# A change to a kernel

A Trainium2 kernel in raw Bass. Each change is traced through the code before it is run; then its result is given, and at the end why.

## The inputs

From the reference program:

~~~python
D_MODEL = 1024
BATCH = 1
SEQ = 1024
DEPTH = 1
DEC_BATCH = 8
DEC_SEQ = 1
PAST_LEN = 2048
PAGE_SIZE = 128
HEAD_DIM = 64
N_HEADS_SB = 8
SB_WIDTH = N_HEADS_SB * HEAD_DIM
SB_BLOCK = 128
SB_BIAS_INIT = -6.0
DIL_CONFIGS = ((128, 1), (512, 4), (2048, 16))
N_DIL_GROUPS = len(DIL_CONFIGS)
HEADS_PER_GROUP = 4
DIL_GROUP_WIDTH = HEADS_PER_GROUP * HEAD_DIM
DIL_WIDTH = N_DIL_GROUPS * DIL_GROUP_WIDTH
IN_SPLITS = (SB_WIDTH,) * 3 + (DIL_WIDTH,) * 3 + (D_MODEL,) * 2
IN_WIDTH = sum(IN_SPLITS)
ROPE_THETA = 10000.0
RMS_EPS = 1e-6
N_EXPERTS = 64
N_EXPERT_GROUPS = 8
TOPK_GROUPS = 4
TOP_K = 8
D_EXPERT = 256
D_SHARED = 256
ROUTED_SCALE = 2.5
MOE_BLOCK_PROMPT = 128
MOE_BLOCK_SAMPLE = 8
kernel_name = 'hybrid_stickbreak_dilated_moe_step'
F32 = jnp.float32
_drawn_inputs = setup_inputs
def setup_inputs(seed: int = 0) -> dict:
    key = jax.random.key(seed)
    ks = iter(jax.random.split(key, 32))
    def nrm(shape, scale=1.0):
        return jax.random.normal(next(ks), shape, jnp.float32) * scale
    def gain(shape):
        return 1.0 + nrm(shape, 0.02)
    n_pages = PAST_LEN // PAGE_SIZE
    n_used = DEC_BATCH * n_pages
    n_pool = n_used + max(1, n_used // 4)
    inp = {}
    inp['x_prompt'] = nrm((BATCH, SEQ, D_MODEL))
    inp['x_sample'] = nrm((DEC_BATCH, DEC_SEQ, D_MODEL))
    inp['cache_sb_kv'] = nrm((DEPTH, n_pool, PAGE_SIZE, 2, N_HEADS_SB, HEAD_DIM))
    inp['page_table'] = jax.random.permutation(next(ks), n_pool)[:n_used].reshape(DEC_BATCH, n_pages).astype(jnp.int32)
    for g, (win, _) in enumerate(DIL_CONFIGS):
        inp['cache_win%d_kv' % g] = nrm((DEPTH, DEC_BATCH, min(win, PAST_LEN), 2, HEADS_PER_GROUP, HEAD_DIM))
    inp['norm1_g'] = gain((DEPTH, D_MODEL))
    inp['w_in'] = nrm((DEPTH, D_MODEL, IN_WIDTH), D_MODEL ** -0.5)
    inp['qn_g'] = gain((DEPTH, HEAD_DIM))
    inp['kn_g'] = gain((DEPTH, HEAD_DIM))
    inp['sb_bias'] = SB_BIAS_INIT + nrm((DEPTH, N_HEADS_SB), 0.1)
    inp['w_br_a'] = nrm((DEPTH, SB_WIDTH, D_MODEL), SB_WIDTH ** -0.5)
    inp['w_br_b'] = nrm((DEPTH, DIL_GROUP_WIDTH, D_MODEL), DIL_GROUP_WIDTH ** -0.5)
    inp['w_out'] = nrm((DEPTH, D_MODEL, D_MODEL), D_MODEL ** -0.5)
    inp['norm2_g'] = gain((DEPTH, D_MODEL))
    inp['w_router'] = nrm((DEPTH, D_MODEL, N_EXPERTS), D_MODEL ** -0.5)
    inp['router_bias'] = nrm((DEPTH, N_EXPERTS), 0.01)
    inp['w_e_gate'] = nrm((DEPTH, N_EXPERTS, D_MODEL, D_EXPERT), D_MODEL ** -0.5)
    inp['w_e_up'] = nrm((DEPTH, N_EXPERTS, D_MODEL, D_EXPERT), D_MODEL ** -0.5)
    inp['w_e_down'] = nrm((DEPTH, N_EXPERTS, D_EXPERT, D_MODEL), D_EXPERT ** -0.5)
    inp['w_s_gate'] = nrm((DEPTH, D_MODEL, D_SHARED), D_MODEL ** -0.5)
    inp['w_s_up'] = nrm((DEPTH, D_MODEL, D_SHARED), D_MODEL ** -0.5)
    inp['w_s_down'] = nrm((DEPTH, D_SHARED, D_MODEL), D_SHARED ** -0.5)
    return inp
def setup_inputs(seed=0):
    import zlib
    import numpy as np
    out = dict(_drawn_inputs(seed))
    spreads = {}
    factors = {'qn_g': 3.554, 'kn_g': 3.178}
    for name, (base, spread) in spreads.items():
        noise = np.random.default_rng([zlib.crc32(name.encode()), seed]).standard_normal(out[name].shape)
        drawn = base * np.exp(spread * noise) if base else spread * noise
        out[name] = __import__('jax').numpy.asarray(drawn.astype(out[name].dtype))
    for name, factor in factors.items():
        out[name] = (out[name] * factor).astype(out[name].dtype)
    return out
~~~

## The kernel

This version passes the check below. Parts that the changes do not touch are left out, as marked.

~~~python
import math
from contextlib import ExitStack
import numpy as np
import concourse.bass as bass
from concourse import mybir
ALU = mybir.AluOpType
ACT = mybir.ActivationFunctionType
F32 = mybir.dt.float32
F32R = mybir.dt.float32r
I32 = mybir.dt.int32
AX_X = mybir.AxisListType.X
P = 128
D = 1024
S = 1024
NS = 8
T = S + NS
NT = S // P + 1
# ... lines 18 to 35 left out
DE = 256
BLK = 160
QT = 4
TAIL = BLK - P
UNITS = BLK // TAIL
# ... lines 41 to 46 left out
GATE_H0 = KC * S + SBW
GATE_W0 = GATE_H0 + KC * S + SBW
# ... lines 49 to 84 left out
STEP = [min(d, S // P) for d in DIL]
def by_residue(ap, g):
    return ap.rearrange("p (r l) -> p r l", r=STEP[g])
def build(nc, a, o):
# ... lines 89 to 93 left out
    scratch = dict(
        ht=dram("ht_scratch", [P, KC * T]),
        samp=dram("samp_scratch", [NS, 3 * SBW + 3 * DW]),
        dv=dram("dv_scratch", [S, DW]),
# ... lines 98 to 106 left out
    with ExitStack() as ctx:
# ... lines 108 to 117 left out
        with ExitStack() as attention:
            turned = attention.enter_context(nc.sbuf_tensor("turned", [P, 20, S], F32))
# ... lines 120 to 131 left out
def phase_project(nc, a, o, sc, ident, turned):
# ... lines 133 to 154 left out
    with ExitStack() as ctx:
# ... lines 156 to 187 left out
        pH = ctx.enter_context(nc.psum_tensor("pH", [P, D], F32))
# ... lines 189 to 206 left out
        hT_psum = sem("hT_psum")
# ... lines 208 to 243 left out
        def stores(i):
# ... lines 245 to 252 left out
            if n >= 3:
                for half in range(items[i]["w"] // GW):
# ... lines 255 to 262 left out
                    w0 = r0 - (S - min(WIN[g], S))
# ... lines 264 to 268 left out
        with nc.Block() as block:
# ... lines 270 to 348 left out
            def _(act):
# ... lines 350 to 369 left out
                def take_hT(t):
                    m = rows_of(t)
                    act.wait_ge(hT_psum, t + 1)
# ... lines 373 to 375 left out
                    act.activation(rawT(t), pH[:, :].rearrange("p (c t) -> p c t", t=P)[:, :, :m], ACT.Copy).then_inc(raw_ready, 1)
# ... lines 377 to 439 left out
            def _(dve):
# ... lines 441 to 445 left out
                def scale_x(t):
# ... lines 447 to 450 left out
                    if t >= 2:
                        dve.wait_ge(hT_psum, t - 1)
# ... lines 453 to 529 left out
            def _(pe):
                def turn_h(t):
# ... lines 532 to 536 left out
                    for c in range(KC):
                        last = pe.transpose(pH[:, c * P:c * P + m], hv[:, c, :], ident[:m, :m])
                    last.then_inc(hT_psum, 1)
# ... lines 540 to 586 left out
def phase_stick(nc, a, o, sc, ident, turned, oT, odT):
# ... lines 588 to 591 left out
    for hp in range(SBH // 2):
        for c in range(S // QC):
# ... lines 594 to 611 left out
    M0 = S // P // 2
# ... lines 613 to 623 left out
    with ExitStack() as ctx:
        sb = lambda name, shape, dt=F32: ctx.enter_context(nc.sbuf_tensor(name, shape, dt))
        sem = sc["semaphore"]
        v = sb("v_rows", [P, S // P, SBW])
# ... lines 628 to 630 left out
        before = sb("before", [P, P])
# ... lines 632 to 704 left out
        with nc.Block() as block:
# ... lines 706 to 736 left out
            def _(dve):
# ... lines 738 to 834 left out
                dve.tensor_copy(oT[:, :, S:T], s_cols).then_inc(s_out_copied, 1)
# ... lines 836 to 948 left out
            def _(pe):
# ... lines 950 to 952 left out
                for i in range(-1, TICKS):
                    j = i - 3
                    if 0 <= j < NI:
# ... lines 956 to 962 left out
                        n = it["hp"] * (S // QC) + it["c"]
# ... lines 964 to 1036 left out
def phase_windows(nc, a, o, sc, ident, turned, odT):
    HALF = S // P // 2
# ... lines 1039 to 1069 left out
    with ExitStack() as ctx:
# ... lines 1071 to 1152 left out
        with nc.Block() as block:
            @block.sync
            def _(sp):
# ... lines 1156 to 1158 left out
                for i in range(NI + 4):
# ... lines 1160 to 1173 left out
                    if j >= 0:
                        it = items[j]
                        sp.wait_ge(packed_ready, j + 1)
                        sp.dma_start(token_rows(sc["od"][it["g"], :S, :], it, it["b"]), packed[:, j % PR, :]).then_inc(packed_out[j % PR], 16)
# ... lines 1178 to 1182 left out
                    if i == PACK[1] + 1:
                        sp.wait_ge(s_packed_ready, 1)
                        for g in range(NG):
                            sp.dma_start(sc["od"][g, S:T, :], s_packed[:, g, :]).then_inc(s_packed_out, 16)
# ... lines 1187 to 1600 left out
def phase_out_route(nc, a, o, sc, ident, turned, expert_row, slot_info):
    NC = T // 3
    NF = DE // P
    NGU = 3 * NF
# ... lines 1605 to 1608 left out
    QW = D // QT
# ... lines 1610 to 1620 left out
    hid = late[:, at:at + NF * T].rearrange("p (f t) -> p f t", f=NF)
    at += NF * T
# ... lines 1623 to 1629 left out
    wd = spare[:, D:D + NF * D].rearrange("p (f n) -> p f n", f=NF)
    at = D + NF * D
# ... lines 1632 to 1637 left out
    by_unit = sc["table"].rearrange("(u p) a -> u (p a)", p=TAIL)
    assert UNITS * TAIL == BLK and (UNITS - 1) * TAIL == P
    assert T * TOPK // (P + 1) * TURN <= NBLK and (T * TOPK + E * (BLK - 1)) // BLK <= NBLK
    with ExitStack() as ctx:
# ... lines 1642 to 1662 left out
        before = sb("before_r", [P, P])
        ones = sb("ones_r", [P, P])
        earlier = sb("earlier", [P, EG, EG])
# ... lines 1666 to 1757 left out
        with nc.Block() as block:
# ... lines 1759 to 1806 left out
            def _(pool):
# ... lines 1808 to 1822 left out
                for q in range(UNITS):
                    pool.indirect_dma_start(table[:, 2 * q * TAIL:2 * (q + 1) * TAIL], None, by_unit,
# ... lines 1825 to 1837 left out
            def _(pe):
# ... lines 1839 to 1846 left out
                def decode_chunk(c):
                    for q in range(QT):
                        last = pe.matmul(pY[32 * q:32 * q + NS, 0, :QW], mixT[:, c, S:T], wo[c][:, q * QW:(q + 1) * QW],
# ... lines 1850 to 1896 left out
                def gate_up(i):
                    n, f = divmod(i, NF)
# ... lines 1899 to 1934 left out
                for t in range(NT):
# ... lines 1936 to 1938 left out
                    for k in range(2):
                        for f in range(NF):
                            last = pe.matmul(pY[:m, t % 2, k * 512:(k + 1) * 512], hid[:, f, t * P:t * P + m], wd[:, f, k * 512:(k + 1) * 512],
                                             start=(f == 0), stop=(f == NF - 1))
# ... lines 1943 to 2000 left out
            def _(dve):
# ... lines 2002 to 2058 left out
                def count_blocks():
# ... lines 2060 to 2066 left out
                    for j in range(CAP):
                        chain(dve.scalar_tensor_tensor(longs, count[:, :], float(j * TAIL), longs, ALU.is_gt, ALU.add))
# ... lines 2069 to 2099 left out
                def hidden(i):
                    n, f = divmod(i, NF)
# ... lines 2102 to 2125 left out
                for b in range(NT + 4):
# ... lines 2127 to 2132 left out
                    if b < NT:
# ... lines 2134 to 2136 left out
                        xt = x[:m, b % 2, :]
                        if b:
                            last = dve.tensor_tensor(xt, pY[:m, b % 2, :], xt, ALU.add)
                        else:
                            for q in range(QT):
                                last = dve.tensor_tensor(x[:NS, 0, q * QW:(q + 1) * QW], pY[32 * q:32 * q + NS, 0, :QW],
                                                         x[:NS, 0, q * QW:(q + 1) * QW], ALU.add)
                        last.then_inc(x1_ready, 1)
                        dve.wait_ge(x1_ready, b + 1)
                        dve.wait_ge(rms_ready, b + 1)
                        chain(dve.reciprocal(rstd[:m, b:b + 1], rms[:m, b:b + 1]))
                        dve.scalar_tensor_tensor(h2[:m, b % 2, :].rearrange("p (c q) -> p q c", c=KC), by_chunk(xt), rstd[:m, b:b + 1],
                                                 by_chunk(gain[:m, :]), ALU.mult, ALU.mult).then_inc(h2_ready, 1)
                        if 2 <= b + 1 < NP:
                            low_mix(b + 1)
                hidden(2)
                count_blocks()
                for i in range(3, NGU - 1):
                    hidden(i)
                dve.wait_ge(table_in, 16 * UNITS)
                chain(dve.tensor_copy(tablef, table_pair[:, :, 0]))
                for q in range(QT):
                    dve.tensor_copy(tail_weight[:, q * (BLK - P):(q + 1) * (BLK - P)], slot_weight[:, P:])
                    last = dve.tensor_scalar(tail_rows[:, q * (BLK - P):(q + 1) * (BLK - P)], tablef[:, P:], float(QT), float(q), ALU.mult, ALU.add)
                last.then_inc(tablef_ready, 1)
                dve.wait_ge(eb_psum, 1)
                dve.tensor_copy(expert_row[0:1, :NBLK], pR[0:1, :NBLK]).then_inc(row_ready, 1)
                hidden(NGU - 1)
                dve.wait_ge(table_psum, 1)
                dve.tensor_copy(slot_info[:, :, 0], pT[:, :NBLK]).then_inc(slots_ready, 1)
                dve.tensor_copy(slot_info[:, :, 1], pT[:, P:P + NBLK]).then_inc(slots_ready, 1)
                dve.tensor_copy(slot_info[:, :, 2].bitcast(F32), pT[:, 2 * P:2 * P + NBLK]).then_inc(slots_ready, 1)
                dve.tensor_copy(slot_info[:, :, 3].bitcast(F32), pT[:, 3 * P:3 * P + NBLK]).then_inc(slots_ready, 1)
                for t in range(NT):
                    m = rows_of(t)
                    dve.wait_ge(shared_ready, t + 1)
                    if t == 0:
                        dve.wait_ge(xs_in, 16 * NT)
                    if t >= 2:
                        dve.wait_ge(x2_out[t % 2], 16 * (t // 2))
                    dve.tensor_tensor(x2[:m, t % 2, :], pY[:m, t % 2, :], x1_row(t), ALU.add).then_inc(x2_ready, 1)
                dve.wait_ge(slots_ready, 4)
                dve.wait_ge(row_ready, 2)
def phase_experts(nc, a, o, sc, ident, turned, expert_row, slot_info):
    U = TURN
    NF = DE // P
    LONG, SHORT = 0, 1
    QW = D // QT
    JC = KC // QT
    LAG = 2
    FQ = DE // QT
    assert QT * TAIL == P
    h2_quarters = sc["h2"].rearrange("t (q n) -> (t q) n", q=QT)
    x2_quarters = sc["x2"].rearrange("t (q n) -> (t q) n", q=QT)
    w, rows, tail, y, y_tail = expert_buffers(turned)
    w_in, rows_in = sc["expert_in"]
    with ExitStack() as ctx:
        sb = lambda name, shape, dt=F32: ctx.enter_context(nc.sbuf_tensor(name, shape, dt))
        sem = sc["semaphore"]
        ghi = sb("w_gu_hi", [P, 2, 2, KC, DE], F32R)
        glo = sb("w_gu_lo", [P, 2, 2, KC, DE], F32R)
        whi = sb("w_e_hi", [P, 2, NF * D], F32R)
        wlo = sb("w_e_lo", [P, 2, NF * D], F32R)
        index = sb("index", [P, 2, 2], I32)
        target = sb("target", [P, 2, 4], I32)
        scale = target[:, :, :].bitcast(F32)
        xhi = sb("xT_hi", [P, 2, KC, P], F32R)
        xlo = sb("xT_lo", [P, 2, KC, P], F32R)
        xt = sb("xT_tail", [P, KC, TAIL])
        silu = sb("silu_e", [P, DE])
        hid = sb("hid_e", [P, NF, P])
        silu_q = sb("silu_tail", [P, FQ])
        hid_q = sb("hid_tail_q", [P, FQ])
        hhi = sb("hid_hi", [P, 2, NF, P], F32R)
        hlo = sb("hid_lo", [P, 2, NF, P], F32R)
        hid_t = sb("hid_tail", [P, NF, TAIL])
        pX = ctx.enter_context(nc.psum_tensor("pX", [P, 2, 512], F32))
        pG = ctx.enter_context(nc.psum_tensor("pG_e", [P, 2, DE], F32))
        pW = ctx.enter_context(nc.psum_tensor("pW_e", [P, 512], F32))
        pH = ctx.enter_context(nc.psum_tensor("pH_e", [P, 512], F32))
# ... lines 2217 to 2223 stand in the diff
        index_ready = sem("e_index_ready")
        target_ready = sem("e_target_ready")
        x_psum = sem("e_x_psum")
        xhi_ready = sem("e_xhi_ready")
        xlo_ready = sem("e_xlo_ready")
        xt_ready = sem("e_xt_ready")
        ghi_ready = sem("e_ghi_ready")
        glo_ready = sem("e_glo_ready")
        whi_ready = sem("e_whi_ready")
        wlo_ready = sem("e_wlo_ready")
        gu_ready = sem("e_gu_ready")
        gut_ready = sem("e_gut_ready")
        silu_ready = sem("e_silu_ready")
        hid_ready = sem("e_hid_ready")
        hid_q_ready = sem("e_hid_q_ready")
        hT_psum = sem("e_hT_psum")
        hhi_ready = sem("e_hhi_ready")
        silu_q_ready = sem("e_silu_q_ready")
        hlo_ready = sem("e_hlo_ready")
        hid_t_ready = sem("e_hid_t_ready")
        y_ready = sem("e_y_ready")
        tail_done = sem("e_tail_done")
# ... lines 2246 to 2252 stand in the diff
            def load_last(eng):
                assert T * TOPK > 2 * U * BLK
                return eng.value_load(expert_row[0:1, NBLK:NBLK + 1], min_val=1, max_val=NBLK // U - 2) + 1
            @block.sync
            def _(sp):
                def expert(it, j):
                    return sp.value_load(expert_row[0:1, bass.ds(it * U + j, 1)], min_val=0, max_val=E - 1)
                def load(e, r, k):
                    sp.dma_start(w[:, r, k, :], expert_weights(a, k, e)).then_inc(w_in[k][r], 16)
                def load_gate_up(it, j):
                    e = expert(it, j)
                    if seen(it, j, 2):
                        if j == LONG:
                            sp.wait_ge(gut_ready, it)
                            sp.nop(nofuse=True)
                        sp.wait_ge(glo_ready, it * (2 * U) + (2 * j - 2))
                    for k in range(2):
                        if seen(it, j, 2 - k):
                            load(e, j, k)
                def load_down(it, j):
                    e = expert(it, j)
                    if seen(it, j, 2):
                        if j == LONG:
                            sp.wait_ge(tail_done, it)
                            sp.nop(nofuse=True)
                        sp.wait_ge(wlo_ready, it * U + (j - 1))
                    load(e, j, 2)
                def body(it):
                    if seen(it, LONG, 1):
                        load_gate_up(it, LONG)
                        load_down(it - 1, SHORT)
                    load_gate_up(it, SHORT)
                    if seen(it, LONG, 1):
                        load_down(it, LONG)
                body(0)
                last = load_last(sp)
                with sp.Fori(1, last + 1) as it:
                    body(it)
                load_down(last, SHORT)
                sp.wait_ge(y_out, last * 48 + 48)
                sp.dma_start(o[1][:, 0], sc["x2"][S:T, :]).then_inc(copied, 16)
                sp.dma_start(half_rows(o[0][0], 0), half_rows(sc["x2"], 0)).then_inc(copied, 16)
                sp.wait_ge(copied, 48)
            @block.gpsimd
            def _(pool):
                def gather(it, j):
                    pool.wait_ge(x_psum, it * 5 if j == SHORT else it * 5 - 2)
                    pool.tensor_copy(index[:, j, :], slot_info[:, bass.ds(it * U + j, 1), 0:2]).then_inc(index_ready, 1)
                    pool.wait_ge(index_ready, it * U + (j - 1))
                    pool.nop(nofuse=True)
                    pool.indirect_dma_start(rows[j], None, sc["h2"], bass.IndirectOffsetOnAxis(ap=index[:, j, 0:1], axis=0),
                                            bounds_check=T - 1, oob_is_err=False).then_inc(rows_in[j], 16)
                    if j == LONG:
                        pool.indirect_dma_start(tail, None, h2_quarters, bass.IndirectOffsetOnAxis(ap=index[:, j, 1:2], axis=0),
                                                bounds_check=QT * T - 1, oob_is_err=False).then_inc(rows_in[j], 16)
                def aim(it, j):
                    pool.tensor_copy(target[:, j, :], slot_info[:, bass.ds(it * U + j, 1), :]).then_inc(target_ready, 1)
                def scatter(it, j):
                    pool.wait_ge(target_ready, it * U + (j + 1))
                    if seen(it, j, 1):
                        pool.wait_ge(y_out, it * 48 + 32 * j)
                    pool.wait_ge(y_copied, it * 3 + 2 * (j == SHORT) + 1)
                    pool.nop(nofuse=True)
                    pool.indirect_dma_start(sc["x2"], bass.IndirectOffsetOnAxis(ap=target[:, j, 0:1], axis=0), y[j], None,
                                            bounds_check=T - 1, oob_is_err=False, compute_op=ALU.add).then_inc(y_out, 16)
                    if j == LONG:
                        pool.wait_ge(y_copied, it * 3 + 2)
                        pool.nop(nofuse=True)
                        pool.indirect_dma_start(x2_quarters, bass.IndirectOffsetOnAxis(ap=target[:, j, 1:2], axis=0), y_tail, None,
                                                bounds_check=QT * T - 1, oob_is_err=False, compute_op=ALU.add).then_inc(y_out, 16)
                def body(it, old):
                    for j in range(U):
                        if old is not None:
                            aim(old, j)
                        if seen(it, j, 2):
                            gather(it, j)
                        if old is not None:
                            scatter(old, j)
                for it in range(LAG):
                    body(it, None)
                last = load_last(pool)
                with pool.Fori(LAG, last + 1) as it:
                    body(it, it - LAG)
                for n in range(LAG):
                    for j in range(U):
                        aim(last - (LAG - 1 - n), j)
                        scatter(last - (LAG - 1 - n), j)
                pool.wait_ge(y_out, last * 48 + 48)
                pool.nop(nofuse=True)
            @block.tensor
            def _(pe):
                def turn_tail(it):
                    pe.wait_ge(rows_in[LONG], it * 32 + 32)
                    if seen(it, LONG, 1):
                        pe.wait_ge(hid_q_ready, it)
                    for c in range(JC):
                        last = pe.transpose(xT_turned[:, c, :], tail[:, c * P:(c + 1) * P], ident[:, :])
                    last.then_inc(x_psum, 1)
                def turn_rows(it, j):
                    r = j
                    if j == SHORT:
                        pe.wait_ge(rows_in[SHORT], it * 16 + 16)
                    if seen(it, j, 1):
                        pe.wait_ge(xlo_ready, it * (2 * U) + 2 * j)
                    for q in range(2):
                        for c in range(4):
                            d0 = (4 * q + c) * P
                            last = pe.transpose(pX[:, q, c * P:(c + 1) * P], rows[r][:, d0:d0 + P], ident[:, :])
                        last.then_inc(x_psum, 1)
                def gate_up_tail(it):
                    pe.wait_ge(xt_ready, it + 1)
                    if seen(it, LONG, 1):
                        pe.wait_ge(hid_q_ready, it)
                    for k in range(2):
                        pe.wait_ge(w_in[k][LONG], it * 16 + 16)
                    for c in range(KC):
                        for q in range(QT):
                            f, h = divmod(q, 2)
                            f0 = c * DE + P * h + f
                            last = pe.matmul(pW[q * TAIL:(q + 1) * TAIL, :2 * FQ], xt[:, c, :],
                                             w[:, LONG, 0:2, f0:f0 + P - 1:NF], start=(c == 0), stop=(c == KC - 1))
                    last.then_inc(gut_ready, 1)
                def gate_up(it, j):
                    r = j % 2
                    pe.wait_ge(xlo_ready, it * (2 * U) + (2 * j + 2))
                    pe.wait_ge(glo_ready, it * (2 * U) + (2 * j + 2))
                    if seen(it, j, 1):
                        pe.wait_ge(hid_ready, it * U + j)
                    n = 0
                    for c in range(KC):
                        for xs, ws in ((xhi, ghi), (xhi, glo), (xlo, ghi)):
                            last = pe.matmul(pG[:, :, :], xs[:, r, c, :], ws[:, r, :, c, :], start=(n == 0), stop=(n == 3 * KC - 1))
                            n += 1
                    last.then_inc(gu_ready, 1)
                def turn_hidden(it, j):
                    pe.wait_ge(hid_ready, it * U + (j + 1))
                    if seen(it, j, 1):
                        pe.wait_ge(hlo_ready, it * U + j)
                    if j == SHORT:
                        pe.wait_ge(hid_t_ready, it + 1)
                    for f in range(NF):
# ... lines 2394 to 2399 stand in the diff
                def down(it, j):
                    r = j % 2
                    pe.wait_ge(hlo_ready, it * U + (j + 1))
                    pe.wait_ge(wlo_ready, it * U + (j + 1))
                    if seen(it, j, 1):
                        pe.wait_ge(y_copied, it * 3 + j)
                    for h in range(2):
                        n = 0
                        for ht, wt in ((hhi, whi), (hhi, wlo), (hlo, whi)):
                            for f in range(NF):
                                last = pe.matmul(pY[:, h * 512:(h + 1) * 512], ht[:, r, f, :],
                                          wt[:, r, f * D + h * 512:f * D + (h + 1) * 512], start=(n == 0), stop=(n == 3 * NF - 1))
                                n += 1
                    last.then_inc(y_ready, 1)
                def down_tail(it):
                    pe.wait_ge(hid_t_ready, it + 1)
                    pe.wait_ge(w_in[2][LONG], it * 16 + 16)
                    if seen(it, LONG, 1):
                        pe.wait_ge(y_copied, it * 3 - 1)
                    for f in range(NF):
                        for q in range(QT):
                            last = pe.matmul(pQ[q * TAIL:(q + 1) * TAIL, :QW], hid_t[:, f, :], w[:, LONG, 2, f * D + q * QW:f * D + (q + 1) * QW],
                                             start=(f == 0), stop=(f == NF - 1))
                    last.then_inc(tail_done, 1)
                def body(it, which):
                    gate_up_tail(it)
                    turn_rows(it, SHORT)
                    gate_up(it, LONG)
                    if which != "first":
                        down(it - 1, SHORT)
                    turn_hidden(it, LONG)
                    if which != "last":
                        turn_tail(it + 1)
                        turn_rows(it + 1, LONG)
                    down_tail(it)
                    gate_up(it, SHORT)
                    down(it, LONG)
                    turn_hidden(it, SHORT)
                turn_tail(0)
                turn_rows(0, LONG)
                body(0, "first")
                last = load_last(pe)
                with pe.Fori(1, last) as it:
                    body(it, "middle")
                body(last, "last")
                down(last, SHORT)
            @block.scalar
            def _(act):
                def gu_high(it, j, k):
                    r = j % 2
                    act.wait_ge(w_in[k][r], it * (U * 8) + 16 * (j // 2 + 1))
                    if seen(it, j, 2):
                        act.wait_ge(gu_ready, it * U + (j - 1))
                    act.activation(ghi[:, r, k, :, :].rearrange("p c f -> p (c f)"), w[:, r, k, :], ACT.Copy).then_inc(ghi_ready, 1)
                def rows_high(it, j, q):
                    r = j % 2
                    act.wait_ge(x_psum, it * 5 + (2 * j + q + 2))
                    if seen(it, j, 2):
                        act.wait_ge(gu_ready, it * U + (j - 1))
                    act.activation(xhi[:, r, 4 * q:4 * q + 4, :], pX[:, q, :].rearrange("p (c t) -> p c t", t=P), ACT.Copy).then_inc(xhi_ready, 1)
                def w_high(it, j):
                    r = j % 2
                    act.wait_ge(w_in[2][r], it * (U * 8) + 16 * (j // 2 + 1))
                    if seen(it, j, 2):
                        act.wait_ge(y_ready, it * U + (j - 1))
                    act.activation(whi[:, r, :], w[:, r, 2, :], ACT.Copy).then_inc(whi_ready, 1)
                def gate_tail(it):
                    act.wait_ge(gut_ready, it + 1)
                    if seen(it, LONG, 1):
                        act.wait_ge(hid_q_ready, it)
                    act.activation(silu_q[:, :], pW[:, :FQ], ACT.Silu).then_inc(silu_q_ready, 1)
                def gate(it, j):
                    act.wait_ge(gu_ready, it * U + (j + 1))
                    if seen(it, j, 1):
                        act.wait_ge(hid_ready, it * U + j)
                    act.activation(silu[:, :], pG[:, 0, :], ACT.Silu).then_inc(silu_ready, 1)
                def hid_high(it, j):
                    r = j % 2
                    act.wait_ge(hT_psum, it * U + (j + 1))
                    if seen(it, j, 2):
                        act.wait_ge(y_ready, it * U + (j - 1))
                    act.activation(hhi[:, r, :, :], hT, ACT.Copy).then_inc(hhi_ready, 1)
                def put(it, j):
                    act.wait_ge(y_ready, it * U + (j + 1))
                    act.wait_ge(target_ready, it * U + (j + 1))
                    if seen(it, j, 2):
                        act.wait_ge(y_out, it * 48 if j == SHORT else it * 48 - 16)
                    act.activation(y[j], pY[:, :], ACT.Copy, scale=scale[:, j, 2:3]).then_inc(y_copied, 1)
                    if j == LONG:
                        act.activation(y_tail, pQ[:, :QW], ACT.Copy, scale=scale[:, j, 3:4]).then_inc(y_copied, 1)
                def body(it, which):
                    gate_tail(it)
                    rows_high(it, SHORT, 0)
                    rows_high(it, SHORT, 1)
                    gu_high(it, SHORT, 0)
                    gate(it, LONG)
                    gu_high(it, SHORT, 1)
                    hid_high(it, LONG)
                    w_high(it, LONG)
                    if which != "first":
                        put(it - 1, SHORT)
                    if which != "last":
                        rows_high(it + 1, LONG, 0)
                        rows_high(it + 1, LONG, 1)
                        gu_high(it + 1, LONG, 0)
                    gate(it, SHORT)
                    if which != "last":
                        gu_high(it + 1, LONG, 1)
                    w_high(it, SHORT)
                    hid_high(it, SHORT)
                    put(it, LONG)
                for k in range(2):
                    gu_high(0, 0, k)
                for q in range(2):
                    rows_high(0, 0, q)
                body(0, "first")
                last = load_last(act)
                with act.Fori(1, last) as it:
                    body(it, "middle")
                body(last, "last")
                put(last, SHORT)
                act.wait_ge(y_out, last * 48 + 48)
                act.dma_start(half_rows(o[0][0], 1), half_rows(sc["x2"], 1)).then_inc(copied, 16)
                act.wait_ge(copied, 48)
            @block.vector
            def _(dve):
                def gu_low(it, j, k):
                    r = j % 2
                    dve.wait_ge(ghi_ready, it * (2 * U) + (2 * j + k + 1))
                    if seen(it, j, 2):
                        dve.wait_ge(gu_ready, it * U + (j - 1))
                    dve.tensor_tensor(glo[:, r, k, :, :].rearrange("p c f -> p (c f)"), w[:, r, k, :],
                                      ghi[:, r, k, :, :].rearrange("p c f -> p (c f)").bitcast(F32), ALU.subtract).then_inc(glo_ready, 1)
                def rows_low(it, j, q):
                    r = j % 2
                    dve.wait_ge(xhi_ready, it * (2 * U) + (2 * j + q + 1))
                    if seen(it, j, 2):
                        dve.wait_ge(gu_ready, it * U + (j - 1))
                    dve.tensor_tensor(xlo[:, r, 4 * q:4 * q + 4, :], pX[:, q, :].rearrange("p (c t) -> p c t", t=P),
                                      xhi[:, r, 4 * q:4 * q + 4, :].bitcast(F32), ALU.subtract).then_inc(xlo_ready, 1)
                def take_tail(it):
                    dve.wait_ge(x_psum, it * 5 + 1)
                    if seen(it, LONG, 1):
                        dve.wait_ge(gut_ready, it)
                    dve.tensor_copy(xt[:, :, :].rearrange("p (q c) t -> p q c t", c=JC),
                                    xT_turned.rearrange("p c (q t) -> p q c t", q=QT)).then_inc(xt_ready, 1)
                def w_low(it, j):
                    r = j % 2
                    dve.wait_ge(whi_ready, it * U + (j + 1))
                    if seen(it, j, 2):
                        dve.wait_ge(y_ready, it * U + (j - 1))
                    dve.tensor_tensor(wlo[:, r, :], w[:, r, 2, :], whi[:, r, :].bitcast(F32), ALU.subtract).then_inc(wlo_ready, 1)
                def gate_tail(it):
                    if seen(it, LONG, 1):
                        dve.wait_ge(hT_psum, it * U - 1)
                    dve.wait_ge(silu_q_ready, it + 1)
                    dve.tensor_tensor(hid_q[:, :], silu_q[:, :], pW[:, FQ:2 * FQ], ALU.mult).then_inc(hid_q_ready, 1)
                def gate(it, j):
                    if seen(it, j, 1):
                        dve.wait_ge(hT_psum, it * U + j)
                    by_half = lambda ap: ap.rearrange("p (q f) -> p f q", f=NF)
                    dve.wait_ge(silu_ready, it * U + (j + 1))
# ... lines 2562 to 2573 stand in the diff
                    rows_low(it, SHORT, 1)
                    gu_low(it, SHORT, 0)
                    gate(it, LONG)
                    gu_low(it, SHORT, 1)
                    hid_low(it, LONG)
                    w_low(it, LONG)
                    if which != "last":
                        take_tail(it + 1)
                        rows_low(it + 1, LONG, 0)
                        rows_low(it + 1, LONG, 1)
                        gu_low(it + 1, LONG, 0)
                    gate(it, SHORT)
                    if which != "last":
                        gu_low(it + 1, LONG, 1)
                    w_low(it, SHORT)
                    hid_low(it, SHORT)
                take_tail(0)
                for k in range(2):
                    gu_low(0, 0, k)
                for q in range(2):
                    rows_low(0, 0, q)
                body(0, "first")
                last = load_last(dve)
                with dve.Fori(1, last) as it:
                    body(it, "middle")
                body(last, "last")
_INS = ['x_prompt', 'x_sample', 'cache_sb_kv', 'page_table', 'cache_win0_kv', 'cache_win1_kv', 'cache_win2_kv',
        'norm1_g', 'w_in', 'qn_g', 'kn_g', 'sb_bias', 'w_br_a', 'w_br_b', 'w_out', 'norm2_g', 'w_router', 'router_bias',
        'w_e_gate', 'w_e_up', 'w_e_down', 'w_s_gate', 'w_s_up', 'w_s_down']
_OUTS = ([(1, S, D), (NS, 1, D), (1, 1, S, 2, SBH, HD), (1, NS, 1, 2, SBH, HD)]
         + [s for w in WIN for s in ((1, 1, min(w, S), 2, GH, HD), (1, NS, w, 2, GH, HD))])
def shape_constants():
    c = {}
    i, j = np.arange(P)[:, None], np.arange(P)[None, :]
    c["ident"] = (i == j).astype(np.float32)
    c["ntri"] = -(i >= j).astype(np.float32)
    c["nones"] = -np.ones((P, P), np.float32)
    c["ones"] = np.ones((P, P), np.float32)
    g = np.arange(EG)
    c["earlier"] = np.broadcast_to((g[None, :] < g[:, None]).astype(np.float32), (P, EG, EG)).copy()
    tok = np.arange(NT)[None, :] * P + i
    c["valid"] = (tok < T).astype(np.float32)
    c["tokid"] = tok.astype(np.int32)
    c["turn_first"] = np.broadcast_to(np.arange(0, NBLK, TURN, dtype=np.float32), (P, NBLK // TURN)).copy()
    c["number"] = i.astype(np.float32)
    c["before"] = (i < j).astype(np.float32)
    jj = np.arange(2 * P)[None, :]
    c["band"] = np.where((jj >= i) & (jj <= i + P), 0, -BIG).astype(np.float32)
    share = DIL[2] // (S // P)
    c["pairs"] = np.where((i % share == j % share) & (j <= i), 0, -BIG).astype(np.float32)
    half = HD // 2
    inv = np.float32(10000.0) ** (-np.arange(half, dtype=np.float32) / np.float32(half))
    pos = np.zeros(NT * P, np.float32)
    pos[:S] = np.arange(S)
    pos[S:] = PAST
    ang = pos[:, None] * inv.astype(np.float32)[None, :]
    c["cos"] = np.cos(ang).astype(np.float32).reshape(NT, P, half).transpose(1, 0, 2).copy()
    c["sin"] = np.sin(ang).astype(np.float32).reshape(NT, P, half).transpose(1, 0, 2).copy()
    return c
def kernel(**inputs):
    import concourse.bacc as _bacc
    from concourse.bass_utils import run_bass_kernel_spmd as _run
    nc = _bacc.Bacc("TRN2", target_bir_lowering=False, num_devices=1)
    arrays, a = {}, {}
    given = {name: np.ascontiguousarray(inputs[name]) for name in _INS}
    given.update(shape_constants())
    for name, arr in given.items():
        arrays[f"in_{name}"] = arr
        a[name] = nc.dram_tensor(f"in_{name}", arr.shape, mybir.dt.from_np(arr.dtype), kind="ExternalInput").ap()
    o = [nc.dram_tensor(f"out_{i}", shape, F32, kind="ExternalOutput").ap() for i, shape in enumerate(_OUTS)]
    build(nc, a, o)
    r = _run(nc, [arrays], core_ids=[0])
    return tuple(r.results[0][f"out_{i}"] for i in range(len(_OUTS)))
~~~

## The check

Each version is built for the chip and then run in the instruction-level simulator with its race detector on. The run must end, and the outputs must be finite and agree with the reference within bounds. A version can fail by a data race, a semaphore race, a deadlock, NaN or inf, wrong values, a read of memory that it has not written, or a refusal by the build. The simulator fills memory that was never written with NaN and refuses most reads of bytes that still belong to an earlier tile.

## Change 1, to the kernel above

~~~diff
--- before.py
+++ after.py
@@ -2217,7 +2217,7 @@
         pY = ctx.enter_context(nc.psum_tensor("pY_e", [P, D], F32))
         pQ = ctx.enter_context(nc.psum_tensor("pQ_e", [P, 512], F32))
         hT = pH[:, :NF * P].rearrange("p (f t) -> p f t", f=NF)
-        gT = pH[:, NF * P:NF * P + NF * TAIL].rearrange("p (f t) -> p f t", f=NF)
+        gT = pQ[:, QW:QW + NF * TAIL].rearrange("p (f t) -> p f t", f=NF)
         xT_turned = pW[:, 2 * FQ:2 * FQ + JC * P].rearrange("p (c n) -> p c n", c=JC)
         pick = ident[:, :].rearrange("p (f h t) -> p h f t", f=NF, h=2)
         y_out = sem("e_y_out")
@@ -2246,7 +2246,7 @@
         y_copied = sem("e_y_copied")
         copied = sem("c_copied")
         def half_rows(ap, h):
-            return ap[h * (S // 2):(h + 1) * (S // 2), :].rearrange("(p n) d -> p (n d)", p=P)
+            return ap[h * (S // 2):(h + 1) * (S // 2), :].rearrange("(n p a) d -> p n (a d)", a=2, n=2)
         def seen(it, j, back):
             return not isinstance(it, int) or it * U + j >= back
         with nc.Block() as block:
@@ -2394,6 +2394,8 @@
                         last = pe.transpose(hT[:, f, :], hid[:, f, :], ident[:, :])
                     if j == LONG:
                         pe.wait_ge(hid_q_ready, it + 1)
+                        if seen(it, LONG, 1):
+                            pe.wait_ge(y_copied, it * 3 - 1)
                         for h in range(2):
                             last = pe.matmul(gT[64 * h:64 * h + 64, :, :], hid_q[:, :], pick[:, h], start=True, stop=True)
                     last.then_inc(hT_psum, 1)
@@ -2562,12 +2564,15 @@
                     dve.tensor_tensor(hid[:, :, :], by_half(silu[:, :]), by_half(pG[:, 1, :]), ALU.mult).then_inc(hid_ready, 1)
                 def hid_low(it, j):
                     r = j % 2
+                    if j == LONG:
+                        dve.wait_ge(hT_psum, it * U + 1)
+                        if seen(it, LONG, 1):
+                            dve.wait_ge(tail_done, it)
+                        dve.tensor_copy(hid_t[:, :, :], gT).then_inc(hid_t_ready, 1)
                     dve.wait_ge(hhi_ready, it * U + (j + 1))
                     if seen(it, j, 2):
                         dve.wait_ge(y_ready, it * U + (j - 1))
                     dve.tensor_tensor(hlo[:, r, :, :], hT, hhi[:, r, :, :].bitcast(F32), ALU.subtract).then_inc(hlo_ready, 1)
-                    if j == LONG:
-                        dve.tensor_copy(hid_t[:, :, :], gT).then_inc(hid_t_ready, 1)
                 def body(it, which):
                     gate_tail(it)
                     rows_low(it, SHORT, 0)
~~~

### Trace

1. Hunks.
- `gT` moves from bank `pH` to bank `pQ`, columns from `QW`.
- `half_rows` gets a new pattern; it shapes the two final DRAM copies `x2` to `o[0][0]`, semaphore `copied`.
- PE `turn_hidden(LONG)` gains a `y_copied` wait before the `gT` matmuls.
- DVE `hid_low`: the `hid_t` copy moves ahead of the `hhi_ready` wait, with new waits on `hT_psum` and `tail_done`.

2. Shapes. QW = 256, TAIL = 32, NF = 2: `gT` is `pQ` columns 256..319 of 512, 128 partitions. `down_tail` writes columns 0..255. Writer: PE matmul; reader: DVE with one PSUM input, both legal. U = 2 follows from LONG, SHORT and 48 = 3×16.

3. `half_rows`. 512 rows = n·p·a = 2·128·2; shape [128, 2, 2048], contiguous last run. Source and destination use the same function, so each row lands on itself, named once. Still three DMAs, matching `copied` 48.

4. PE writing `gT` against ACT reading `pQ`. `y_copied` order: put(0,LONG) gives 1, 2 (`y_tail`), put(0,SHORT) gives 3, put(1,LONG) 4, 5. The `y_tail` read of trip it is count 3·it+2. New wait at it=1: 2; it=2: 5; generally 3(it−1)+2. This is exactly the previous `y_tail` read. `seen(0,LONG,1)` is false, with no earlier read. Can it hang? put(it−1,LONG) needs `y_ready` from down(it−1,LONG), earlier on PE, and `target_ready`/`y_out` from Pool; `down_tail(it)` already waits the same value, and PE's down(it−1,SHORT) waits `y_copied` 3(it−1)+1 just before. The second activation carries no wait of its own, so the count arrives.

5. `y_tail` read against its writer. put waits `y_ready` from down(it,LONG), issued after `down_tail(it)`; the Trainium skill, PSUM page, states matmuls complete in program order. Unchanged by the diff.

6. DVE read of `gT`. `hT_psum` counts turn_hidden: LONG of trip it gives 2·it+1; it=0: 1, it=1: 3. The increment sits on the last `gT` matmul, so bytes are written first. Does anything else touch bank `pQ` then? PE `down_tail(it)` waits `hid_t_ready` it+1, the copy's completion. ACT's `y_tail` read of trip it follows `down_tail(it)`; that of it−1 precedes the `gT` write by step 4. Next `gT` write (it+1): PE has already passed `hid_t_ready` it+1 in `down_tail(it)`. No collision remains.

7. `hid_t` overwrite. `down_tail(it−1)` reads it and raises `tail_done` to it; the new wait `tail_done >= it` covers this, and that instruction precedes turn_hidden(it) on PE, so no cycle forms. Formerly the `y_ready` wait covered it.

8. Written-bits in `pQ`. The PSUM page says `first_mm` clears bits over bank × written quadrants, data kept. The `gT` matmuls use start=True, M=64, h=0 quadrants 0-1, h=1 quadrants 2-3: each overwrites. `down_tail` then opens each quadrant q with start at f=0 and accumulates at f=1; no `gT` matmul falls between them. The clear happens after `gT` was copied, and the previous `pQ[:, :QW]` result was read before the `gT` write. Values hold.

9. Row tiles. `gT` matmul: stationary `hid_q` [128, 64], K=128; `down_tail` K=128. Same row tile, so the page's warning on different row tiles does not apply.

10. Bank `pH`, now only `hT`. ACT `hid_high` reads after `hT_psum`; DVE `hlo` reads after `hhi_ready`; PE rewrites after `hlo_ready` it·U+j. The DVE copy running alongside ACT's `hT` read is now in another bank. The SHORT wait on `hid_t_ready` it+1 stays satisfiable.

11. DVE neighbours. Before the copy stands `gu_low` (writes `glo`), after it the `hlo` subtract; neither shares bytes with `hid_t` or `gT`. The copy has one SBUF operand, the output, so the quadrant hang rule has no A in it. DVE blocks on `hT_psum` 2·it+1 where it earlier blocked on `hhi_ready`, which implied that count: no new cycle.

12. Semaphore ambiguity. `y_copied` has one incrementer (ACT, strict FIFO), `hT_psum` and `tail_done` only PE. All three waited values are already waited elsewhere or monotone counts. Last trip: `last` is a register, `seen` true, values follow the same formulas; `it*3 − 1` is positive from it=1.

13. Weighing. No fault certain on any schedule was found. The riskiest new access is the PE write of `gT` into the bank that ACT reads for `y_tail`; `pe.wait_ge(y_copied, it * 3 - 1)` closes it, and `hid_t_ready` closes the DVE side. A smaller risk is the builder's handling of the 3-D DRAM pattern. The forecast is a pass.

Verdict before the run: it passes the check (chance of passing: 88 in 100).

### Result

The version passed the check. It also gave the right result on a Trainium2 chip.

## Why change 1 passed

A near version failed with a data race:

~~~text
PsumBankConflict: PSUM bank conflict (core 0): DVE READ(pH_e) and the earlier Activation READ(pH_e) both use PSUM bank 4, partitions 0-31, and nothing orders them: the earlier instruction is Activation instruction #914 and engine DVE is only synchronized with Activation instructions through #913.
Prior Instruction I-17664 : ACT Activation wait:S[e_hT_psum]>=1 out=[dt.float32r@hid_hi_set:[[512, 128], [1, 256]]] in=[dt.float32@pH_e_set:[[512, 128], [1, 256]], 0, 1, 0] func=ActivationFunctionType.Copy  update:S[e_hhi_ready]++1
[cut]
~~~

From that version to this one:

~~~diff
--- before.py
+++ after.py
@@ -2218,5 +2218,5 @@
         pQ = ctx.enter_context(nc.psum_tensor("pQ_e", [P, 512], F32))
         hT = pH[:, :NF * P].rearrange("p (f t) -> p f t", f=NF)
-        gT = pH[:, NF * P:NF * P + NF * TAIL].rearrange("p (f t) -> p f t", f=NF)
+        gT = pQ[:, QW:QW + NF * TAIL].rearrange("p (f t) -> p f t", f=NF)
         xT_turned = pW[:, 2 * FQ:2 * FQ + JC * P].rearrange("p (c n) -> p c n", c=JC)
         pick = ident[:, :].rearrange("p (f h t) -> p h f t", f=NF, h=2)
@@ -2395,4 +2395,6 @@
                     if j == LONG:
                         pe.wait_ge(hid_q_ready, it + 1)
+                        if seen(it, LONG, 1):
+                            pe.wait_ge(y_copied, it * 3 - 1)
                         for h in range(2):
                             last = pe.matmul(gT[64 * h:64 * h + 64, :, :], hid_q[:, :], pick[:, h], start=True, stop=True)
~~~

The riskiest edit is the `hid_t` copy moving ahead of `dve.wait_ge(hhi_ready, it * U + (j + 1))`. It now waits on `hT_psum`, the same count that releases ScalarE's `hid_high` read of `hT`, so both engines read PSUM together. In the original kernel the `hhi_ready` wait ordered them.

The deciding rule is in the Trainium skill, "PSUM — Partial Sum Buffer": two engines on one bank and quadrant collide, read against read and on disjoint columns too. The message agrees. In the near version `gT` stayed in `pH`, and the message names a DVE read of `pH_e`, which is the `gT` copy, since the `hlo` subtract still waits on `hhi_ready`, unordered against the Activation copy I-17664 into `hid_hi`.

`gT = pQ[:, QW:QW + NF * TAIL]` takes the copy out of that bank. `pQ` has other users. ScalarE's `y_tail` read of the previous trip is `y_copied` count 3(it−1)+2, and `pe.wait_ge(y_copied, it * 3 - 1)` holds the `gT` matmuls, and so the copy, behind it. No run of a version lacking only that wait is shown. `down_tail` waits on `hid_t_ready` before it writes `pQ`, and `tail_done` guards the overwrite of `hid_t`.

The trace in hindsight. Step 10 decided it: the copy running beside ScalarE's `hT` read is in another bank, which is the pair the near version's message shows. Steps 4 and 6 closed the accesses to `pQ`.

In step 10 the `hlo_ready` wait stands under `seen(it, j, 1)`; it=0, LONG skips it, but that is the first write, so the step holds for every rewrite. The other counts hold too.

Step 2 took U = 2 by inference, since the definition of `TURN` is left out. The result settles step 13's doubt on the 3-D DRAM pattern: it built and gave right values.

To carry over. When a VectorE PSUM read is moved ahead of a wait on ScalarE, check every ScalarE and TensorE access to the same bank, reads and disjoint columns included. When the region moves to another bank, order it against each user of that bank.
